# A change to a kernel

A Trainium2 kernel in Tile for eight cores. Each change is traced through the code before it is run; then its result is given, and at the end why.

## The inputs

From the reference program:

~~~python
D_MODEL = 1024
BATCH = 1
SEQ = 256
DEPTH = 2
D_MIX = D_MODEL
HG_HEADS = 4
HG_DK = 128
HG_DV = 128
HG_W = HG_HEADS * HG_DV
HG_CHUNK = 64
NSA_HEADS = 8
NSA_KV_HEADS = 2
NSA_DH = 64
NSA_G = NSA_HEADS // NSA_KV_HEADS
NSA_W = NSA_HEADS * NSA_DH
KV_W = NSA_KV_HEADS * NSA_DH
CMP_BLOCK = 32
CMP_STRIDE = 16
CMP_HIDDEN = 128
SLC_BLOCK = 64
SLC_TOPK = 16
SLC_Q_BLOCK = 64
WINDOW = 512
Q_BLOCK = 128
FORCE_SCORE = 1e4
ROPE_THETA = 500000.0
ROPE_DIM = NSA_DH // 4
PLE_DIM = 256
RMS_EPS = 1e-6
IN_SPLITS = (HG_W,) * 5 + (NSA_W,) + (KV_W,) * 6 + (3 * NSA_HEADS, NSA_W)
IN_COLS = 5 * HG_W + NSA_W + 6 * KV_W + 3 * NSA_HEADS + NSA_W
kernel_name = "hymba_hgrn2_nsa_trunk"
_drawn_inputs = setup_float32
def setup_float32(seed: int = 0) -> dict:
    key = jax.random.key(0)
    ks = jax.random.split(key, 16)
    n = jax.random.normal
    f32 = jnp.float32
    return {
        "x": n(ks[0], (BATCH, SEQ, D_MODEL), f32),
        "p": n(ks[1], (DEPTH, BATCH, SEQ, PLE_DIM), f32),
        "norm_g": 1.0 + 0.05 * n(ks[2], (DEPTH, D_MODEL), f32),
        "w_in": n(ks[3], (DEPTH, D_MODEL, IN_COLS), f32) * D_MODEL ** -0.5,
        "hgrn_lb": 0.5 * n(ks[4], (DEPTH, HG_HEADS * HG_DK), f32),
        "hgrn_onorm_g": 1.0 + 0.05 * n(ks[5], (DEPTH, HG_DV), f32),
        "nsa_qnorm_g": 1.0 + 0.05 * n(ks[6], (DEPTH, NSA_DH), f32),
        "nsa_knorm_g": 1.0 + 0.05 * n(ks[7], (DEPTH, 3, NSA_DH), f32),
        "cmp_pe": 0.1 * n(ks[8], (DEPTH, 2, CMP_BLOCK, NSA_DH), f32),
        "cmp_w1": n(ks[9], (DEPTH, 2, CMP_BLOCK * NSA_DH, CMP_HIDDEN), f32) * (CMP_BLOCK * NSA_DH) ** -0.5,
        "cmp_w2": n(ks[10], (DEPTH, 2, CMP_HIDDEN, NSA_DH), f32) * CMP_HIDDEN ** -0.5,
        "w_out": n(ks[11], (DEPTH, D_MIX, D_MODEL), f32) * (0.5 * D_MIX ** -0.5),
        "ple_norm_g": 1.0 + 0.05 * n(ks[12], (DEPTH, D_MODEL), f32),
        "w_pg": n(ks[13], (DEPTH, D_MODEL, D_MODEL), f32) * D_MODEL ** -0.5,
        "w_pp": n(ks[14], (DEPTH, PLE_DIM, D_MODEL), f32) * (0.5 * PLE_DIM ** -0.5),
    }
def setup_float32(seed=0):
    import zlib
    import numpy as np
    out = dict(_drawn_inputs(seed))
    spreads = {}
    factors = {'norm_g': 3.066,
     'hgrn_onorm_g': 7.117,
     'nsa_qnorm_g': 8.0,
     'nsa_knorm_g': 8.0,
     'cmp_pe': 7.868,
     'ple_norm_g': 24.582}
    for name, (base, spread) in spreads.items():
        noise = np.random.default_rng([zlib.crc32(name.encode()), seed]).standard_normal(out[name].shape)
        drawn = base * np.exp(spread * noise) if base else spread * noise
        out[name] = __import__('jax').numpy.asarray(drawn.astype(out[name].dtype))
    for name, factor in factors.items():
        out[name] = (out[name] * factor).astype(out[name].dtype)
    return out
def setup_inputs():
    return {k: jnp.asarray(v).astype(jnp.bfloat16) for k, v in setup_float32(0).items()}
~~~

## The kernel

This version passes the check below.

~~~python
import numpy as np
import concourse.bass as bass
from concourse import mybir
F32, BF, F16 = mybir.dt.float32, mybir.dt.bfloat16, mybir.dt.float16
AF = mybir.ActivationFunctionType
OP = mybir.AluOpType
AX = mybir.AxisListType
EPS = 1e-6
G8 = [list(range(8))]
ALL = ("core_a", "core_b", "hbm")
LEV = (1, 2, 4, 8, 16, 32)
def input_shard_spec():
    return {"p": (None, None, ALL, None)}
def bc(ap, axis, n):
    a = ap.unsqueeze(axis)
    s = list(a.shape)
    s[axis] = n
    return a.to_broadcast(s)
def custom(ap, off, dims):
    return bass.AP(tensor=ap.tensor, offset=ap.offset + off, ap=[list(ap.ap[0])] + [list(d) for d in dims])
def tables():
    i = np.arange(128)
    ident = np.eye(128, dtype=np.float32)
    lev = [ident]
    s = i[:, None]
    for h in LEV:
        j = np.arange(64)
        t = ((j // h) * 2 * h + h + j % h)[None, :]
        lev.append(((s // (2 * h) == t // (2 * h)) & ((s // h) % 2 == 0)).astype(np.float32))
    h16 = np.concatenate([ident, -ident] + lev, 1).astype(np.float16)
    tri = np.where(i[None, :] <= i[:, None], 0.0, -1e30).astype(np.float32)
    neg1 = np.concatenate([np.zeros((128, 128), np.float32), tri], 1)
    c = np.arange(16)
    q = np.arange(256)
    ok = (16 * c[None, :] + 31 <= q[:, None]) & (c[None, :] < 15)
    cn = np.where(ok, 0.0, -1e30).astype(np.float32)
    cn[:, 15] = -60000.0
    cneg = cn.reshape(2, 128, 16).transpose(1, 0, 2).reshape(128, 32)
    cnegT = np.zeros((128, 256), np.float32)
    cnegT[0:16] = cn.T
    b16 = np.concatenate([ident, neg1, tri.T, cneg, cnegT], 1).astype(mybir.dt.np(BF))
    pos = np.arange(256, dtype=np.float32)
    inv = (np.float32(500000.0) ** (-np.arange(0, 16, 2, dtype=np.float32) / np.float32(16))).astype(np.float32)
    ang = (pos[:, None] * inv[None, :]).astype(np.float32)
    co, si = np.cos(ang), np.sin(ang)
    C = np.concatenate([co, co], 1).reshape(2, 128, 16).transpose(1, 0, 2)
    S = np.concatenate([-si, si], 1).reshape(2, 128, 16).transpose(1, 0, 2)
    blk = (i[:, None] % 32 == i[None, :] % 32).astype(np.float32)
    f32 = np.concatenate([blk, C.reshape(128, 32), S.reshape(128, 32)], 1).astype(np.float32)
    return b16, h16, f32
def kernel(tc, ins, outs):
    nc = tc.nc
    V, A, P, T, SP = nc.vector, nc.scalar, nc.gpsimd, nc.tensor, nc.sync
    b16, h16, f32 = tables()
    tb = nc.inline_tensor(b16, name="tab_b")
    th = nc.inline_tensor(h16, name="tab_h")
    tf = nc.inline_tensor(f32, name="tab_f")
    with tc.sbuf_pool(name="sb", bufs=1) as sb, tc.psum_pool(name="ps", bufs=1) as ps, tc.manual_schedule():
        cnt = [0]
        def S(shape, dt=F32, tag=None):
            cnt[0] += 1
            return sb.tile(list(shape), dt, name=f"s{cnt[0]}", tag=tag or f"s{cnt[0]}")
        def B(i, shape=(128, 512), dt=F32):
            cnt[0] += 1
            return ps.tile(list(shape), dt, name=f"p{cnt[0]}", tag=f"b{i}")
        def mm(out, l, r, st=True, sp=True, tp=None):
            kw = {} if tp is None else {"tile_position": tp}
            return T.matmul(out, lhsT=l, rhs=r, start=st, stop=sp, skip_group_check=True, **kw)
        xs = S([128, 2, 1024], BF)
        X = ins["x"][0].rearrange("(t p) d -> p t d", p=128)
        SP.dma_start(out=xs[:, 0, :], in_=X[:, 0, :])
        A.dma_start(out=xs[:, 1, :], in_=X[:, 1, :])
        ch = S([128, 768], F16)
        A.dma_start(out=ch[:, 0:256], in_=th[:, 0:256])
        idh, nidh, m0 = ch[:, 0:128], ch[:, 128:256], ch[:, 256:384]
        masks = ch[:, 384:768].rearrange("p (l t) -> p l t", l=6)
        var = S([128, 2], F32)
        V.memset(var[:], 1.0)
        A.activation(var[:, 0:1], var[:, 1:2], AF.Square)
        mhalf = S([128, 2], F32)
        P.memset(mhalf[:], -0.5)
        pdm = S([128, 1], F32)
        P.memset(pdm[:], 1.0)
        P.tensor_tensor(pdm[:], pdm[:], mhalf[:, 0:1], OP.pow)
        rows = S([36, 128], BF)
        P.dma_start(out=rows[0:16, :], in_=ins["norm_g"][:, :].rearrange("l (k p) -> (l k) p", p=128))
        P.dma_start(out=rows[16:32, :], in_=ins["ple_norm_g"][:, :].rearrange("l (k p) -> (l k) p", p=128))
        P.dma_start(out=rows[32:34, :], in_=ins["hgrn_onorm_g"][:, :])
        gq = S([128, 2, 64], BF)
        P.dma_start(out=gq[:], in_=ins["nsa_qnorm_g"][:, :].unsqueeze(0).to_broadcast([128, 2, 64]))
        gk = S([128, 2, 192], BF)
        P.dma_start(out=gk[:], in_=ins["nsa_knorm_g"][:, :, :].rearrange("l b d -> l (b d)").unsqueeze(0).to_broadcast([128, 2, 192]))
        pidr = nc.partition_id()
        pid = pidr
        pe_s = S([128, 64], BF)
        P.dma_start(out=pe_s[:], in_=ins["cmp_pe"][:, :, :, :].rearrange("l k t d -> (l k t) d"))
        cw2 = S([128, 4, 64], BF)
        P.dma_start(out=cw2[:], in_=ins["cmp_w2"][:, :, :, :].rearrange("l k h d -> h (l k) d"))
        cb = S([128, 800], BF)
        cf = S([128, 192], F32)
        blk = cf[:, 0:128]
        ropC = cf[:, 128:160].rearrange("p (t c) -> p t c", t=2)
        ropS = cf[:, 160:192].rearrange("p (t c) -> p t c", t=2)
        idb, neg1, triT = cb[:, 0:128], cb[:, 128:384], cb[:, 384:512]
        tri = cb[:, 256:384]
        cneg = cb[:, 512:544].rearrange("p (t c) -> p t c", t=2)
        cnegT = cb[0:16, 544:800]
        junk = S([128, 1024], BF)
        for t in range(2):
            A.activation(junk[:], xs[:, t, :], AF.Square, scale=1.0 / 32, accum_out=var[:, t:t + 1])
        A.dma_start(out=cf[:], in_=tf[:, :])
        A.dma_start(out=cb[:], in_=tb[:, :])
        isN = SP.snap(pid // 4)
        r = SP.snap(pid % 4)
        r2 = SP.snap(r // 2)
        rN = SP.snap(isN * r)
        r2N = SP.snap(isN * r2)
        base = SP.snap((r - rN) * 128)
        wts = [S([128, 8, 664], BF) for _ in range(2)]
        def lin(h0, n0, per):
            return nc.s_assert_within(h0 + isN * (n0 - h0) + base + (rN if per == 128 else r2N) * per, 0, 4376 - per)
        ko = [SP.snap(lin(512 + 64 * j, 3328 + 256 * j, 64)) for j in range(2)]
        lbr = S([2, 128], BF)
        pend = []
        def ldma(dst, src):
            SP.dma_start(out=dst, in_=src)
            pend.append(dst)
            if len(pend) > 3:
                SP.keepalive_nop([SP.lower_ap(pend[-4])])
        of = {}
        def load_w(l):
            W = ins["w_in"][l].rearrange("(k p) n -> p k n", p=128)
            def ld(o, n, src):
                ldma(wts[l][:, :, o:o + n], W[:, :, bass.ds(src, n)])
            for j in range(2):
                ld(128 + 64 * j, 64, ko[j])
            if not of:
                of["q"] = SP.snap(lin(0, 2560, 128))
            ld(0, 128, of["q"])
            if "v" not in of:
                of["v"] = [SP.snap(lin(1024 + 64 * j, 3456 + 256 * j, 64)) for j in range(2)]
            for j in range(2):
                ld(256 + 64 * j, 64, of["v"][j])
            ldma(wts[l][:, :, 384:408], W[:, :, 3840:3864])
            if l == 0:
                SP.dma_start(out=lbr[:], in_=ins["hgrn_lb"][:, bass.ds(r * 128, 128)])
                SP.dma_start(out=ch[:, 256:768], in_=th[:, 256:768])
                of["c"] = [SP.snap(lin(1536 + 64 * j, 3072 + 128 * j, 64)) for j in range(2)]
                of["z"] = SP.snap(lin(2048, 3864, 128))
            for j in range(2):
                ld(408 + 64 * j, 64, of["c"][j])
            if l == 0:
                load_rest(0)
        def load_rest(l):
            W = ins["w_in"][l].rearrange("(k p) n -> p k n", p=128)
            def ldz():
                SP.dma_start(out=wts[l][:, :, 536:664], in_=W[:, :, bass.ds(of["z"], 128)])
            with tc.If(pidr < 4) as c:
                ldz()
            with c.Else():
                load_cw1(l)
                ldz()
        cw1 = [S([128, 32, 128], BF) for _ in range(2)]
        wo = [S([128, 1024], BF), S([128, 8, 1024], BF)]
        wg = [S([128, 8, 1024], BF) for _ in range(2)]
        wp = [S([128, 2, 1024], BF) for _ in range(2)]
        def load_cw1(l):
            for q in range(2):
                for kv in range(2):
                    W = ins["cmp_w1"][l, kv].rearrange("(t d) h -> d t h", d=64)
                    ldma(cw1[l][kv * 64:kv * 64 + 64, 16 * q:16 * q + 16], W[:, 16 * q:16 * q + 16])
        def load_big(dst, src, nk):
            W = src.rearrange("(k p) n -> p k n", p=128)
            for k in range(nk):
                ldma(dst[:, k, :], W[:, k, :])
        load_w(0)
        xo = S([128, 256], BF)
        for j in range(4):
            SP.dma_start(out=xo[32 * j:32 * j + 32, :], in_=ins["x"][0, bass.ds(pid * 32, 32), 256 * j:256 * j + 256])
        psb = S([32, 2, 256], BF)
        SP.dma_start(out=psb[:], in_=ins["p"][:, 0].rearrange("l t e -> t l e"))
        ldma(wo[0][:], ins["w_out"][0, bass.ds(pid * 128, 128), :])
        load_big(wp[0], ins["w_pp"][0], 2)
        load_big(wg[0], ins["w_pg"][0], 8)
        load_w(1)
        oneh = S([128, 128], F16)
        epsc = S([128, 1], F32)
        ones1 = S([128, 1], F32)
        o128 = S([128, 1], BF)
        KT = S([128, 2, 2, 256], F16)
        kcB = S([128, 2, 16], F16)
        VCB = S([64, 128], F16)
        P16 = S([128, 2, 2, 32], F16)
        ec = S([128, 2, 2, 16], F32)
        Vv = S([128, 2, 2, 65], F16)
        KC = [S([128, 288], F16) for _ in range(2)]
        jb = B(6, (128, 512))
        def warm(n, w=256):
            for _ in range(n):
                mm(jb[:, 0:w], ch[:, 0:128], ch[:, 0:w])
        dx = S([128, 2, 128], F16)
        hg0 = S([128, 8, 8, 32], F16)
        gcol = S([128, 34], F32)
        pt = B(7, (128, 34))
        V.memset(oneh[:], 1.0)
        V.memset(epsc[:], EPS)
        V.memset(ones1[:], 1.0)
        V.memset(o128[:], 1.0 / 128)
        V.memset(KT[:], 0.0)
        V.memset(kcB[:], 0.0)
        V.memset(VCB[:], 0.0)
        V.memset(P16[:], 0.0)
        V.memset(ec[:], 1e-30)
        V.memset(Vv[:], 1.0)
        vn = V.snap(pidr % 4 * 2)
        warm(6)
        xT = [[B(2 * t + i, (128, 4, 128)) for i in range(2)] for t in range(2)]
        vare = S([128, 2], F32)
        for t in range(2):
            V.tensor_scalar(vare[:, t:t + 1], var[:, t:t + 1], EPS, None, OP.add)
            P.tensor_tensor(vare[:, t:t + 1], vare[:, t:t + 1], mhalf[:, 0:1], OP.pow)
            V.tensor_scalar(dx[:, t, :], idh, vare[:, t:t + 1], None, OP.mult)
            if t == 0:
                mm(pt[:], rows[0:34, :], idh[0:34, 0:34])
                warm(2, 128)
                V.tensor_copy(gcol[:], pt[:])
            for k in range(8):
                mm(xT[t][k // 4][:, k % 4, :], xs[:, t, k * 128:k * 128 + 128], dx[:, t, :])
        for t in range(2):
            for i in range(2):
                if t == 0 and i == 1:
                    for k in range(4, 8):
                        A.activation(hg0[:, k, 0:4, :].rearrange("p r c -> p (r c)"), xT[0][1][:, k - 4, :], AF.Copy, scale=gcol[:, k:k + 1])
                else:
                    V.tensor_tensor(hg0[:, 4 * i:4 * i + 4, 4 * t:4 * t + 4, :].rearrange("p k r c -> p k (r c)"), xT[t][i][:], bc(gcol[:, 4 * i:4 * i + 4], 2, 128), OP.mult)
        def setup_late():
            pl = B(5, (128, 2), BF)
            T.transpose(pl[:], lbr[:], idb[0:2, 0:2])
            lbt = S([128, 2], F32)
            V.tensor_copy(lbt[:], pl[:])
            lbc = S([128, 4], F32)
            P.memset(lbc[:, 0:2], 0.5)
            dl = S([128, 1], F32)
            P.tensor_tensor(dl[:], lbt[:, 1:2], lbt[:, 0:1], OP.subtract)
            A.activation(dl[:], dl[:], AF.Tanh, scale=0.5)
            P.tensor_scalar(lbc[:, 3:4], dl[:], -0.25, 0.25, OP.mult, OP.add)
            P.tensor_scalar(lbc[:, 2:3], lbc[:, 3:4], -1.0, 1.0, OP.mult, OP.add)
            nb = S([128, 2], F32)
            P.tensor_scalar(nb[:, 0:1], lbc[:, 1:2], -1.0, None, OP.mult)
            P.tensor_scalar(nb[:, 1:2], lbc[:, 3:4], -1.0, None, OP.mult)
            return lbc, nb
        Gv = S([128, 2, 4, 64], F32)
        for l in range(2):
            P.tensor_scalar(Gv[:, l, 0:2, :], bc(gq[:, l, :], 1, 2), 0.125, None, OP.mult)
            P.tensor_copy(Gv[:, l, 2:4, :], gk[:, l, 64:192].rearrange("p (b d) -> p b d", b=2))
        gkc = S([16, 2, 64], F32)
        P.tensor_scalar(gkc[:], gk[0:16, :, 0:64], 0.5, None, OP.mult)
        gon4 = S([128, 2], F32)
        P.tensor_scalar(gon4[:], gcol[:, 32:34], 0.25, None, OP.mult)
        def pe_setup():
            pp_ = B(7, (128, 128), BF)
            T.transpose(pp_[0:64, :], pe_s[:], idb)
            for l in range(2):
                for kv in range(2):
                    A.activation(KC[l][kv * 64:kv * 64 + 64, 256:288], pp_[0:64, l * 64 + kv * 32:l * 64 + kv * 32 + 32], AF.Copy)
        lbs = []
        def odd(ap, h):
            return ap.rearrange("p (b two c) -> p b two c", two=2, c=h)[:, :, 1, :]
        def hgrn(l, hg, yT):
            w = wts[l]
            if l == 0:
                lbs.append(setup_late())
            lbc, nb = lbs[0]
            def hk(k):
                return hg[:, k].rearrange("p r c -> p (r c)")
            def ht(k, t):
                return hg[:, k, 4 * t:4 * t + 4].rearrange("p r c -> p (r c)")
            fq = B(0, (128, 2, 256))
            qp = B(1, (128, 256))
            for k in range(8):
                mm(fq[:, 0, :], w[:, k, 128:256], hk(k), k == 0, k == 7)
            for k in range(8):
                mm(qp[:], w[:, k, 0:128], hk(k), k == 0, k == 7)
            ft = S([128, 256], F32, "hft")
            A.activation(ft[:], fq[:, 0, :], AF.Tanh, scale=0.5)
            tot = S([128, 512], F32, "htot")
            QK = S([128, 2, 256], F16, "hqk")
            V.tensor_scalar(tot[:, 0:256], ft[:], lbc[:, 2 * l + 1:2 * l + 2], lbc[:, 2 * l:2 * l + 1], OP.mult, OP.add)
            A.activation(QK[:, 1, :], ft[:], AF.Identity, scale=nb[:, l:l + 1], bias=lbc[:, 2 * l + 1:2 * l + 2])
            V.tensor_tensor(QK[:, 0, :], qp[:], tot[:, 0:256], OP.mult)
            q0 = S([128, 256], F16, "hq0")
            A.activation(q0[:], qp[:], AF.Copy)
            offs = {}
            o, n, h = 0, 256, 1
            while h <= 64:
                offs[h] = o
                if h < 64:
                    P.tensor_tensor(tot[:, o + n:o + n + n // 2], tot[:, o:o + n:2], tot[:, o + 1:o + n:2], OP.mult)
                o, n, h = o + n, n // 2, h * 2
            vp = B(4, (128, 2, 128))
            v = S([128, 2, 128], F16, "hv")
            def vproj(t):
                for k in range(8):
                    mm(vp[:, t, :], ht(k, t), w[:, k, 256:384], k == 0, k == 7)
            gz = B(5, (128, 2, 256))
            fill = [(j, k) for j in (1, 0) for k in range(8)]
            def gzproj(n):
                for _ in range(n):
                    if fill:
                        j, k = fill.pop(0)
                        mm(gz[:, j, :], w[:, k, 408 + j * 128:536 + j * 128], hk(k), k == 0, k == 7)
            gm0 = S([128, 2, 128], F16, "hgm0")
            gm = S([128, 6, 2, 64], F16, "hgm")
            gm7 = S([64, 2, 64], F16, "hgm7")
            gm8 = S([128, 128], F16, "hgm8")
            def gmat(i, n=64):
                return B(2 + i % 2, (128, 2, n))
            def update(h):
                nb_ = 256 // (2 * h)
                dst = custom(QK[:], h, [[256 - h, 2], [2 * h, nb_], [1, h]])
                mul = custom(tot[:], offs[h], [[1, 2], [2, nb_], [0, h]])
                V.tensor_tensor(dst, dst, mul, OP.mult)
            def G(i, h):
                g = gmat(i)
                for t in range(2):
                    mm(g[:, t, :].rearrange("p (b c) -> p b c", c=h), QK[:, 1, t * 128:t * 128 + 128], odd(QK[:, 0, t * 128:t * 128 + 128], h))
                return g
            oT = B(7, (128, 256))
            def PV(i, h):
                for t in range(2):
                    mm(odd(oT[:, t * 128:t * 128 + 128], h), v[:, t, :], gm[:, i, t, :].rearrange("p (b c) -> p b c", c=h), False, False)
            vproj(0)
            g0 = gmat(0, 128)
            g = G(1, 1)
            for t in range(2):
                mm(g0[:, t, :], QK[:, 1, t * 128:t * 128 + 128], q0[:, t * 128:t * 128 + 128])
            vproj(1)
            A.activation(v[:], vp[:], AF.Copy)
            update(1)
            V.tensor_tensor(gm0[:], g0[:], bc(m0, 1, 2), OP.mult)
            z16 = S([128, 256], F32, "hz")
            tz = S([128, 2, 256], F32, "htz")
            for i in range(6):
                h = LEV[i]
                gn = G(i + 2, 2 * h)
                V.tensor_tensor(gm[:, i], g[:], bc(masks[:, i, :], 1, 2), OP.mult)
                if i < 4:
                    gzproj(4)
                if i == 1:
                    A.activation(z16[:], gz[:, 1, :], AF.Copy, scale=gon4[:, l:l + 1])
                if i == 3:
                    A.activation(tz[:], gz[:], AF.Tanh, scale=0.5)
                    A.activation(tz[:], tz[:], AF.Identity, bias=ones1[:])
                    P.tensor_tensor(z16[:], tz[:, 1, :], z16[:], OP.mult)
                    P.tensor_tensor(z16[:], tz[:, 0, :], z16[:], OP.mult)
                if i == 0:
                    for t in range(2):
                        mm(oT[:, t * 128:t * 128 + 128], v[:, t, :], gm0[:, t, :], t == 0, False)
                else:
                    PV(i - 1, LEV[i - 1])
                update(2 * h)
                g = gn
            A.activation(gm7[:], g[0:64], AF.Copy)
            gx = B(0, (128, 128))
            mm(gx[:], QK[:, 1, 0:128], QK[:, 0, 128:256])
            A.activation(gm8[:], gx[:], AF.Copy)
            PV(5, 32)
            for t in range(2):
                mm(odd(oT[:, t * 128:t * 128 + 128], 64)[:, 0, :], v[0:64, t, :], gm7[:, t, :], False, t == 0)
            mm(oT[:, 128:256], v[:, 0, :], gm8[:], False, True)
            sq = S([128, 256], BF, "hsq")
            A.activation(sq[:], oT[:], AF.Square)
            y1 = S([128, 256], F32, "hy1")
            V.tensor_tensor(y1[:], oT[:], z16[:], OP.mult)
            vq = B(2, (128, 2))
            for t in range(2):
                mm(vq[:, t:t + 1], sq[:, t * 128:t * 128 + 128], o128[:])
            ro = S([128, 2], F32, "hro")
            V.tensor_scalar(ro[:], vq[:], EPS, None, OP.add)
            P.tensor_tensor(ro[:], ro[:], mhalf[:], OP.pow)
            dg = S([128, 2, 128], F16, "hdg")
            for t in range(2):
                V.tensor_scalar(dg[:, t, :], idh, ro[:, t:t + 1], None, OP.mult)
            vr = B(3, (128, 256))
            mm(vr[:], oneh[:], dg[:].rearrange("p t q -> p (t q)"))
            V.tensor_tensor(yT[:].rearrange("p s t -> p (s t)"), y1[:], vr[:], OP.mult)
        def nsa(l, hg, yT):
            w = wts[l]
            def hk(k):
                return hg[:, k].rearrange("p r c -> p (r c)")
            def ht(k, t):
                return hg[:, k, 4 * t:4 * t + 4].rearrange("p r c -> p (r c)")
            dmy = S([128, 1], F32, "ndmy")
            A.activation(dmy[:], epsc[:], AF.Tanh)
            tk = [B(t, (128, 408)) for t in range(2)]
            czs, hh_, kps = [], [], []
            usq = S([128, 2, 4, 64], F32, "nusq")
            rs = S([128, 2, 4], F32, "nrs")
            UG = S([128, 2, 4, 64], F16, "nug")
            t1 = S([128, 2, 4, 16], F32, "nt1")
            t2 = S([128, 2, 4, 16], F32, "nt2")
            NR = S([128, 2, 6, 64], F16, "nNR")
            QT = S([128, 2, 256], F16, "nqt")
            gtf = S([128, 2, 24], F32, "ngtf")
            gt = S([128, 2, 6], F32, "ngt")
            def proj(t, a, b):
                for k in range(8):
                    mm(tk[t][:, a:b], ht(k, t), w[:, k, a:b], k == 0, k == 7)
            def czproj(bank):
                cz = B(bank, (128, 256))
                for k in range(8):
                    mm(cz[:], w[:, k, 408:536], hk(k), k == 0, k == 7)
                A.activation(KC[l][:, 0:256], cz[:], AF.Copy)
            def s1(t):
                A.activation(usq[:, t].rearrange("p v d -> p (v d)"), tk[t][:, 0:256], AF.Square, scale=0.125)
                V.tensor_tensor(UG[:, t], tk[t][:, 0:256].rearrange("p (v d) -> p v d", v=4), Gv[:, l], OP.mult)
            def s2(t):
                V.tensor_reduce(rs[:, t], usq[:, t], AX.X, OP.add)
                V.tensor_scalar(rs[:, t], rs[:, t], EPS, None, OP.add)
                swp = custom(UG[:, t], 8, [[64, 4], [-8, 2], [1, 8]])
                sa = (t2[:, t].rearrange("p v (a b) -> p v a b", a=2), swp, bc(ropS[:, t, :].rearrange("p (a b) -> p a b", a=2), 1, 4), OP.mult)
                if t == 0:
                    P.tensor_tensor(*sa)
                P.tensor_tensor(rs[:, t], rs[:, t], bc(mhalf[:, 0], 1, 4), OP.pow)
                return sa
            def s3(t, sa):
                V.tensor_tensor(t1[:, t], UG[:, t, :, 0:16], bc(ropC[:, t, :], 1, 4), OP.mult)
                if t == 1:
                    V.tensor_tensor(*sa)
                V.tensor_tensor(t1[:, t], t1[:, t], t2[:, t], OP.add)
                V.tensor_tensor(NR[:, t, 2:6, 16:64], UG[:, t, :, 16:64], bc(rs[:, t], 2, 48), OP.mult)
                V.tensor_tensor(NR[:, t, 2:6, 0:16], t1[:, t], bc(rs[:, t], 2, 16), OP.mult)
                (P if t else V).tensor_tensor(NR[:, t, 0:2], UG[:, t, 0:2, :], bc(rs[:, t, 0:2], 2, 64), OP.mult)
            def vgate(t):
                A.activation(Vv[:, t, :, 0:64], tk[t][:, 256:384].rearrange("p (b d) -> p b d", b=2), AF.Copy)
                A.activation(gtf[:, t], tk[t][:, 384:408], AF.Tanh, scale=0.5)
            kT, qT = [None] * 2, [None] * 2
            def trans(t):
                kT[t] = B(4 - 2 * t, (128, 2, 128))
                qT[t] = B(5 - t, (128, 2, 128))
                for hh in range(2):
                    for b in range(2):
                        mm(kT[t][hh * 64:hh * 64 + 64, b, :], NR[:, t, 4 + b, :], idh, tp=(0, hh * 64))
                mm(qT[t][:, 0, :], NR[:, t, 2:4, :].rearrange("p v d -> p (v d)"), idh)
                mm(qT[t][:, 1, :], NR[:, t, 0:2, :].rearrange("p v d -> p (v d)"), idh)
            def evac_k(t):
                for hh in range(2):
                    sl = slice(hh * 64, hh * 64 + 64)
                    A.activation(KT[sl, :, hh, t * 128:t * 128 + 128], kT[t][sl], AF.Copy)
            def conv(a, b):
                if a == 0:
                    hh_.extend([B(3, (128, 17)), B(7, (128, 17))])
                for j in range(a, b):
                    for kv in range(2):
                        sl = slice(kv * 64, kv * 64 + 64)
                        mm(hh_[kv][:], cw1[l][sl, j, :], KC[l][sl, j:j + 257:16], j == 0, j == 31)
            hc = S([128, 2, 17], F32, "nhc")
            ub = S([128, 2, 15], F32, "nub")
            ut = S([128, 2, 15], F32, "nut")
            hs = S([128, 2, 15], F16, "nhs")
            ksq = S([16, 64], F32, "nksq")
            kss = S([16, 1], F32, "nkss")
            kc1 = S([16, 64], F32, "nkc1")
            kcn = S([16, 64], F16, "nkcn")
            tz = S([128, 256], F32, "ntz")
            zz = S([128, 256], F32, "nzz")
            mx = S([128, 2, 4], F32, "nmx")
            dN = S([128, 2, 4, 128], F16, "ndN")
            mc = S([128, 2, 2], F32, "nmc")
            dcm = S([128, 2, 2], F32, "ndcm")
            PTC = S([64, 256], F16, "nPTC")
            den = S([128, 2, 4], F32, "nden")
            ow = S([128, 2, 4, 64], F16, "now")
            PT = [S([128, 4, 128], F16, f"nPT{i}") for i in range(3)]
            def hidden():
                for kv in range(2):
                    A.activation(hc[:, kv, :], hh_[kv][:], AF.Copy)
                eng = V if l == 0 else P
                eng.tensor_tensor(ub[:], hc[:, :, 0:15], bc(hc[:, :, 16], 2, 15), OP.add)
            def hidden2():
                A.activation(ut[:], ub[:], AF.Tanh, scale=0.5)
            def hidden3():
                V.scalar_tensor_tensor(hs[:], ut[:], 1.0, ub[:], OP.add, OP.mult)
            def kproj():
                kp = B(7, (128, 128))
                mm(kp[0:15, 0:64], hs[:, 0, :], cw2[:, 2 * l, :])
                mm(kp[0:15, 64:128], hs[:, 1, :], cw2[:, 2 * l + 1, :])
                mm(kp[32:47, 64:128], hs[:, 1, :], cw2[:, 2 * l + 1, :], tp=(0, 32))
                kps.append(kp)
            def kstat():
                kp = kps[0]
                A.activation(ksq[0:15], kp[0:15, 0:64], AF.Square, scale=1.0 / 16, accum_out=kss[0:15])
            def kstat2():
                kp = kps[0]
                (V if l == 0 else P).tensor_scalar(kss[0:15], kss[0:15], EPS, None, OP.add)
                P.tensor_tensor(kss[0:15], kss[0:15], mhalf[0:15, 0:1], OP.pow)
                A.activation(VCB[0:15, 0:64], kp[0:15, 64:128], AF.Copy, scale=0.5)
                A.activation(VCB[32:47, 64:128], kp[32:47, 64:128], AF.Copy, scale=0.5)
            def knorm():
                V.scalar_tensor_tensor(kcn[0:15], kps[0][0:15, 0:64], kss[0:15], gkc[0:15, l, :], OP.mult, OP.mult)
            def ktrans():
                kcT = B(7, (128, 16))
                for hh in range(2):
                    mm(kcT[hh * 64:hh * 64 + 64, 0:15], kcn[0:15], idh[0:15, 0:15], tp=(0, hh * 64))
                for hh in range(2):
                    sl = slice(hh * 64, hh * 64 + 64)
                    if l == 0:
                        V.tensor_copy(kcB[sl, hh, 0:15], kcT[sl, 0:15])
                    else:
                        A.activation(kcB[sl, hh, 0:15], kcT[sl, 0:15], AF.Copy)
            def cscore():
                Sc = B(7, (128, 2, 2, 16))
                for t in range(2):
                    mm(Sc[:, t], idb, bc(cneg[:, t], 1, 2), t == 0, False)
                    mm(Sc[:, t], QT[:, 1, t * 128:t * 128 + 128], kcB[:], False, True)
                V.tensor_reduce(mc[:], Sc[:], AX.X, OP.max)
                V.tensor_tensor(ec[:, :, :, 0:15], Sc[:, :, :, 0:15], bc(mc[:], 3, 15), OP.subtract)
                A.activation(ec[:, :, :, 0:15], ec[:, :, :, 0:15], AF.Exp)
            def cweight():
                V.tensor_reduce(dcm[:], ec[:], AX.X, OP.add)
                V.reciprocal(dcm[:], dcm[:])
                V.tensor_tensor(dcm[:], gt[:, :, 0:2], dcm[:], OP.mult)
                V.tensor_tensor(P16[:, :, :, 0:15], ec[:, :, :, 0:15], bc(dcm[:], 3, 15), OP.mult)
            def ctrans():
                pc = B(7, (64, 2, 128))
                for t in range(2):
                    mm(pc[:, t], P16[:, t].rearrange("p h c -> p (h c)"), idh)
                A.activation(PTC[:], pc[:].rearrange("p t q -> p (t q)"), AF.Copy)
            def gates():
                V.tensor_scalar(gt[:].rearrange("p t (b h) -> p t b h", b=3), gtf[:].rearrange("p t (b e) -> p t b e", b=3)[:, :, :, bass.ds(vn, 2)], 1.0, None, OP.add)
            def norm(t):
                V.reciprocal(den[:, t], om[t][:, :, 64])
                V.tensor_tensor(den[:, t], gt[:, t, 2:6], den[:, t], OP.mult)
                V.tensor_tensor(ow[:, t], om[t][:, :, 0:64], bc(den[:, t], 2, 64), OP.mult)
            def zproj(bank):
                nz = B(bank, (128, 256))
                for k in range(8):
                    mm(nz[:], w[:, k, 536:664], hk(k), k == 0, k == 7)
                A.activation(tz[:], nz[:], AF.Tanh, scale=0.5)
                A.activation(zz[:], nz[:], AF.Copy)
            def zpool():
                P.tensor_scalar(tz[:], tz[:], 1.0, None, OP.add)
                P.tensor_tensor(zz[:], tz[:], zz[:], OP.mult)
            proj(0, 0, 256)
            s1(0)
            sa0 = s2(0)
            proj(1, 0, 256)
            proj(0, 256, 408)
            s1(1)
            sa1 = s2(1)
            s3(0, sa0)
            proj(1, 256, 408)
            if l == 0:
                pe_setup()
            else:
                czproj(2)
            vgate(0)
            trans(0)
            evac_k(0)
            A.activation(QT[:, :, 0:128], qT[0][:], AF.Copy)
            vgate(1)
            s3(1, sa1)
            S0 = B(5, (128, 4, 128))
            if l == 0:
                czproj(7)
            else:
                conv(0, 14)
            mm(S0[:], idb, bc(tri, 1, 4), True, False)
            for b in range(2):
                mm(S0[:, 2 * b:2 * b + 2, :], QT[:, 0, 0:128], KT[:, b, :, 0:128], False, b == 1)
            trans(1)
            evac_k(1)
            V.tensor_reduce(mx[:, 0, :], S0[:], AX.X, OP.max)
            P.tensor_tensor(dN[:, 0, 0:2, :], bc(nidh, 1, 2), bc(mx[:, 0, 0:2], 2, 128), OP.mult)
            V.tensor_copy(QT[:, :, 128:256], qT[1][:])
            S1 = [B(b, (128, 2, 256)) for b in range(2)]
            for b in range(2):
                mm(S1[b][:], idb, bc(neg1, 1, 2), True, False)
            if l == 1:
                conv(14, 32)
                hidden()
            for b in range(2):
                mm(S1[b][:], QT[:, 0, 128:256], KT[:, b], False, True)
            V.tensor_reduce(mx[:, 1, 0:2], S1[0][:], AX.X, OP.max)
            A.activation(dN[:, 0, 2, :], nidh, AF.Copy, scale=mx[:, 0, 2:3])
            if l == 1:
                hidden2()
                hidden3()
            A.activation(dN[:, 0, 3, :], nidh, AF.Copy, scale=mx[:, 0, 3:4])
            V.tensor_reduce(mx[:, 1, 2:4], S1[1][:], AX.X, OP.max)
            for j in range(4):
                V.tensor_scalar(dN[:, 1, j, :], nidh, mx[:, 1, j:j + 1], None, OP.mult)
            ST = [B(2, (128, 4, 128)), B(3, (128, 4, 128)), B(4, (128, 4, 128))]
            def smm(i):
                kt, qt = ((0, 0), (0, 1), (1, 1))[i]
                if kt == qt:
                    mm(ST[i][:], idb, bc(triT, 1, 4), True, False)
                for j in range(4):
                    mm(ST[i][:, j, :], KT[:, j // 2, j % 2, kt * 128:kt * 128 + 128], QT[:, 0, qt * 128:qt * 128 + 128], kt != qt and j == 0, False)
            def expo(i):
                mm(ST[i][:], oneh[:], dN[:, 1 if i else 0], False, True)
                A.activation(PT[i][:], ST[i][:], AF.Exp)
            om = [B(5, (128, 4, 65)), B(4, (128, 4, 65))]
            yps = B(2, (128, 256))
            def om0():
                for j in range(4):
                    mm(om[0][:, j, :], PT[0][:, j, :], Vv[:, 0, j // 2, :], j == 0, True)
            def om1():
                for j in range(4):
                    mm(om[1][:, j, :], PT[1][:, j, :], Vv[:, 0, j // 2, :], j == 0, False)
                for j in range(4):
                    mm(om[1][:, j, :], PT[2][:, j, :], Vv[:, 1, j // 2, :], False, True)
            def ymm(t):
                sl = slice(t * 128, t * 128 + 128)
                for b in range(2):
                    mm(yps[:, sl], ow[:, t, 2 * b:2 * b + 2, :].rearrange("p h d -> p (h d)"), idh, t == 0 and b == 0, False)
            gates()
            smm(0)
            expo(0)
            smm(1)
            smm(2)
            if l == 1:
                kproj()
                kstat()
                kstat2()
                zproj(0)
                expo(1)
                knorm()
                zpool()
                om0()
                expo(2)
                ktrans()
                norm(0)
                cscore()
                om1()
                ymm(0)
                cweight()
                ctrans()
                norm(1)
                ymm(1)
            else:
                warm(3)
                expo(1)
                om0()
                conv(0, 32)
                norm(0)
                hidden()
                hidden2()
                hidden3()
                expo(2)
                kproj()
                kstat()
                kstat2()
                zproj(0)
                om1()
                knorm()
                ktrans()
                zpool()
                cscore()
                norm(1)
                ymm(0)
                ymm(1)
                warm(2)
                cweight()
                ctrans()
            warm(1)
            mm(yps[:], VCB[:], PTC[:], False, True)
            for t in range(2):
                sl = slice(t * 128, t * 128 + 128)
                V.scalar_tensor_tensor(yT[:].rearrange("p s t -> p (s t)")[:, sl], yps[:, sl], 0.25, zz[:, sl], OP.mult, OP.mult)
        def exchange(dst, src, pattern, **kw):
            with tc.collective(replica_groups=G8, shared_outs=[dst], sems=1) as cc:
                (s,) = cc.sems
                n = cc.remote_dma_broadcast_einops(dst, src, remote_sem=s, **{kw.get("kind", "repeat"): pattern})
                cc.wait_inc(s, n, acquire=[dst])
        def ctile(j):
            return slice(32 * j, 32 * j + 32)
        def colmm(bank, lhs, rhs, n):
            o = B(bank, (128, 256))
            for k in range(n):
                for j in range(4):
                    mm(o[ctile(j), :], lhs(k), rhs(k, j), k == 0, k == n - 1, tp=(0, 32 * j))
            return o
        def var_of(x, scale):
            vs = S([128, 1], F32)
            A.activation(junk[:, 0:256], x, AF.Square, scale=1.0 / 32, accum_out=vs[:])
            q = B(3, (128, 1))
            mm(q[:], blk, vs[:])
            v_ = S([128, 1], F32)
            V.tensor_scalar(v_[:], q[:], EPS, scale, OP.add, OP.mult if scale else OP.bypass)
            P.tensor_tensor(v_[:], v_[:], mhalf[:, 0:1], OP.pow)
            return v_
        def gains(o):
            return gcol[:, o:o + 8].rearrange("p (g f) -> p f g", f=2).unsqueeze(3).to_broadcast([128, 2, 4, 32])
        hg = hg0
        hres = xo
        for l in range(2):
            yT = S([128, 8, 32], F16)
            with tc.If(pidr < 4) as c:
                hgrn(l, hg, yT)
            with c.Else():
                nsa(l, hg, yT)
            if l == 0:
                hpart = S([128, 8, 256], F16)
                for c4 in range(4):
                    pb = B(c4, (128, 2, 256))
                    for s2 in range(2):
                        for j in range(4):
                            mm(pb[ctile(j), s2, :], yT[:, 2 * c4 + s2, :], wo[0][:, 256 * j:256 * j + 256], tp=(0, 32 * j))
                    if c4 % 2:
                        A.activation(hpart[:, 2 * c4:2 * c4 + 2, :], pb[:], AF.Copy)
                    else:
                        V.tensor_copy(hpart[:, 2 * c4:2 * c4 + 2, :], pb[:])
                hrec = S([128, 8, 256], F16)
                exchange(hrec[:], hpart[:], "R p S f -> S p R f", kind="rearrange")
                SP.keepalive_nop([SP.lower_ap(hrec[:, 0, 0:1])])
                load_rest(1)
            else:
                hrec = S([128, 8, 32], F16)
                exchange(hrec[:], yT[:], "R p S f -> S p R f", kind="rearrange")
            dmt = S([128, 1], F32)
            A.activation(dmt[:], epsc[:], AF.Tanh)
            ppt = B(4, (128, 2, 32), BF)
            for e in range(2):
                T.transpose(ppt[:, e, :], psb[:, l, e * 128:e * 128 + 128], idb[0:32, 0:32])
            pT = S([128, 2, 32], BF)
            V.tensor_copy(pT[:], ppt[:])
            pq = colmm(5, lambda k: pT[:, k, :], lambda k, j: wp[l][:, k, 256 * j:256 * j + 256], 2)
            pph = S([128, 256], F32)
            A.activation(pph[:], pq[:], AF.Copy, scale=0.5)
            hpp = S([128, 256], F32)
            P.tensor_tensor(hpp[:], pph[:], hres[:], OP.add)
            warm(7, 512)
            if l == 0:
                po = B(0, (128, 256))
                for k in range(8):
                    mm(po[:], idh, hrec[:, k, :], k == 0, k == 7)
            else:
                po = colmm(0, lambda k: hrec[:, k, :], lambda k, j: wo[1][:, k, 256 * j:256 * j + 256], 8)
            h16 = S([128, 256], F16)
            V.tensor_tensor(h16[:], po[:], hres[:], OP.add)
            eT = B(1, (128, 2, 128), F16)
            for f in range(2):
                T.transpose(eT[:, f, :], h16[:, f * 128:f * 128 + 128], idh)
            hT = S([128, 2, 4, 32], F16)
            V.tensor_tensor(hT[:], eT[:].rearrange("p f (g c) -> p f g c", g=4), gains(16 + 8 * l), OP.mult)
            hp = S([128, 256], F32)
            V.tensor_tensor(hp[:], po[:], hpp[:], OP.add)
            rh = var_of(h16[:], 4.0)
            pg = colmm(2, lambda k: hT[:, k % 2, k // 2, :], lambda k, j: wg[l][:, k, 256 * j:256 * j + 256], 8)
            gg = S([128, 256], F32)
            A.activation(gg[:], pg[:], AF.Tanh, scale=rh[:])
            V.tensor_tensor(gg[:], gg[:], pph[:], OP.mult)
            if l == 0:
                h2 = S([128, 256], F16)
                V.tensor_tensor(h2[:], gg[:], hp[:], OP.add)
                warm(5, 512)
                hg = S([128, 8, 8, 32], F16)
                hn = S([128, 4, 2, 32], F16)
                rn = var_of(h2[:], None)
                h2f = S([128, 256], F32)
                dn = S([128, 128], F16)
                V.tensor_scalar(dn[:], idh, rn[:], None, OP.mult)
                warm(3, 512)
                e2 = B(1, (128, 2, 128))
                for f in range(2):
                    mm(e2[:, f, :], h2[:, f * 128:f * 128 + 128], dn[:])
                V.tensor_tensor(hn[:].rearrange("p g f c -> p f g c"), e2[:].rearrange("p f (g c) -> p f g c", g=4), gains(8), OP.mult)
                warm(7, 512)
                exchange(hg[:], hn[:].rearrange("p g f c -> p (g f) c"), "R p k c -> S p k R c")
                P.tensor_tensor(h2f[:], gg[:], hp[:], OP.add)
                hres = h2f
                SP.keepalive_nop([SP.lower_ap(hg[:, 0, 0, 0:1])])
                load_big(wo[1], ins["w_out"][1], 8)
                load_big(wp[1], ins["w_pp"][1], 2)
                load_big(wg[1], ins["w_pg"][1], 8)
            else:
                of = S([128, 256], BF)
                V.tensor_tensor(of[:], gg[:], hp[:], OP.add)
                fin = S([128, 8, 256], BF)
                exchange(fin[:], of[:], "R p f -> S p R f")
                for j in range(4):
                    eng = SP if j % 2 == 0 else A
                    eng.dma_start(out=outs[0][0].rearrange("(r t) d -> t r d", t=32)[:, :, 256 * j:256 * j + 256], in_=fin[ctile(j)])
~~~

## The check

Each version is built for the chip and then run in the instruction-level simulator with its race detector on. The run must end, and the outputs must be finite and agree with the reference within bounds. A version can fail by a data race, a semaphore race, a deadlock, NaN or inf, wrong values, a read of memory that it has not written, or a refusal by the build. The simulator fills memory that was never written with NaN and refuses most reads of bytes that still belong to an earlier tile. Tile gives a tile its slot at its first write; tiles of one tag take their slots in the order in which the code first writes them, while other ready work may be reordered; a deadlock over slots is found when the kernel is built.

## Change 1, to the kernel above

~~~diff
--- before.py
+++ after.py
@@ -137,6 +137,13 @@
             if not of:
                 of["q"] = SP.snap(lin(0, 2560, 128))
             ld(0, 128, of["q"])
+            if l == 0:
+                load_wb(0)
+                load_rest(0)
+        def load_wb(l):
+            W = ins["w_in"][l].rearrange("(k p) n -> p k n", p=128)
+            def ld(o, n, src):
+                ldma(wts[l][:, :, o:o + n], W[:, :, bass.ds(src, n)])
             if "v" not in of:
                 of["v"] = [SP.snap(lin(1024 + 64 * j, 3456 + 256 * j, 64)) for j in range(2)]
             for j in range(2):
@@ -149,8 +156,6 @@
                 of["z"] = SP.snap(lin(2048, 3864, 128))
             for j in range(2):
                 ld(408 + 64 * j, 64, of["c"][j])
-            if l == 0:
-                load_rest(0)
         def load_rest(l):
             W = ins["w_in"][l].rearrange("(k p) n -> p k n", p=128)
             def ldz():
@@ -158,14 +163,14 @@
             with tc.If(pidr < 4) as c:
                 ldz()
             with c.Else():
-                load_cw1(l)
+                load_cw1(l, (0, 1) if l == 0 else (1,))
                 ldz()
         cw1 = [S([128, 32, 128], BF) for _ in range(2)]
         wo = [S([128, 1024], BF), S([128, 8, 1024], BF)]
         wg = [S([128, 8, 1024], BF) for _ in range(2)]
         wp = [S([128, 2, 1024], BF) for _ in range(2)]
-        def load_cw1(l):
-            for q in range(2):
+        def load_cw1(l, qs=(0, 1)):
+            for q in qs:
                 for kv in range(2):
                     W = ins["cmp_w1"][l, kv].rearrange("(t d) h -> d t h", d=64)
                     ldma(cw1[l][kv * 64:kv * 64 + 64, 16 * q:16 * q + 16], W[:, 16 * q:16 * q + 16])
@@ -449,7 +454,7 @@
                     A.activation(KT[sl, :, hh, t * 128:t * 128 + 128], kT[t][sl], AF.Copy)
             def conv(a, b):
                 if a == 0:
-                    hh_.extend([B(3, (128, 17)), B(7, (128, 17))])
+                    hh_.extend([B(3 if l else 1, (128, 17)), B(7, (128, 17))])
                 for j in range(a, b):
                     for kv in range(2):
                         sl = slice(kv * 64, kv * 64 + 64)
@@ -504,10 +509,7 @@
                     mm(kcT[hh * 64:hh * 64 + 64, 0:15], kcn[0:15], idh[0:15, 0:15], tp=(0, hh * 64))
                 for hh in range(2):
                     sl = slice(hh * 64, hh * 64 + 64)
-                    if l == 0:
-                        V.tensor_copy(kcB[sl, hh, 0:15], kcT[sl, 0:15])
-                    else:
-                        A.activation(kcB[sl, hh, 0:15], kcT[sl, 0:15], AF.Copy)
+                    V.tensor_copy(kcB[sl, hh, 0:15], kcT[sl, 0:15])
             def cscore():
                 Sc = B(7, (128, 2, 2, 16))
                 for t in range(2):
@@ -532,12 +534,15 @@
                 V.reciprocal(den[:, t], om[t][:, :, 64])
                 V.tensor_tensor(den[:, t], gt[:, t, 2:6], den[:, t], OP.mult)
                 V.tensor_tensor(ow[:, t], om[t][:, :, 0:64], bc(den[:, t], 2, 64), OP.mult)
-            def zproj(bank):
-                nz = B(bank, (128, 256))
-                for k in range(8):
-                    mm(nz[:], w[:, k, 536:664], hk(k), k == 0, k == 7)
-                A.activation(tz[:], nz[:], AF.Tanh, scale=0.5)
-                A.activation(zz[:], nz[:], AF.Copy)
+            nzs = [None]
+            def zproj(a, b):
+                if a == 0:
+                    nzs[0] = B(0, (128, 256))
+                for k in range(a, b):
+                    mm(nzs[0][:], w[:, k, 536:664], hk(k), k == 0, k == 7)
+            def zact():
+                A.activation(tz[:], nzs[0][:], AF.Tanh, scale=0.5)
+                A.activation(zz[:], nzs[0][:], AF.Copy)
             def zpool():
                 P.tensor_scalar(tz[:], tz[:], 1.0, None, OP.add)
                 P.tensor_tensor(zz[:], tz[:], zz[:], OP.mult)
@@ -545,26 +550,29 @@
             s1(0)
             sa0 = s2(0)
             proj(1, 0, 256)
+            s1(1)
+            if l == 1:
+                czproj(2)
             proj(0, 256, 408)
-            s1(1)
             sa1 = s2(1)
             s3(0, sa0)
             proj(1, 256, 408)
             if l == 0:
                 pe_setup()
-            else:
-                czproj(2)
             vgate(0)
+            if l == 1:
+                vgate(1)
             trans(0)
             evac_k(0)
             A.activation(QT[:, :, 0:128], qT[0][:], AF.Copy)
-            vgate(1)
+            if l == 0:
+                vgate(1)
             s3(1, sa1)
             S0 = B(5, (128, 4, 128))
             if l == 0:
                 czproj(7)
             else:
-                conv(0, 14)
+                conv(0, 20)
             mm(S0[:], idb, bc(tri, 1, 4), True, False)
             for b in range(2):
                 mm(S0[:, 2 * b:2 * b + 2, :], QT[:, 0, 0:128], KT[:, b, :, 0:128], False, b == 1)
@@ -577,7 +585,7 @@
             for b in range(2):
                 mm(S1[b][:], idb, bc(neg1, 1, 2), True, False)
             if l == 1:
-                conv(14, 32)
+                conv(20, 32)
                 hidden()
             for b in range(2):
                 mm(S1[b][:], QT[:, 0, 128:256], KT[:, b], False, True)
@@ -614,22 +622,23 @@
                 sl = slice(t * 128, t * 128 + 128)
                 for b in range(2):
                     mm(yps[:, sl], ow[:, t, 2 * b:2 * b + 2, :].rearrange("p h d -> p (h d)"), idh, t == 0 and b == 0, False)
-            gates()
             smm(0)
-            expo(0)
-            smm(1)
-            smm(2)
             if l == 1:
                 kproj()
                 kstat()
+                expo(0)
+                smm(1)
+                smm(2)
                 kstat2()
-                zproj(0)
+                zproj(0, 8)
                 expo(1)
-                knorm()
-                zpool()
                 om0()
                 expo(2)
+                knorm()
                 ktrans()
+                zact()
+                zpool()
+                gates()
                 norm(0)
                 cscore()
                 om1()
@@ -639,27 +648,33 @@
                 norm(1)
                 ymm(1)
             else:
-                warm(3)
+                expo(0)
+                smm(1)
+                smm(2)
+                conv(0, 16)
                 expo(1)
-                om0()
-                conv(0, 32)
-                norm(0)
+                conv(16, 32)
                 hidden()
                 hidden2()
                 hidden3()
+                gates()
+                om0()
+                norm(0)
                 expo(2)
+                zproj(0, 4)
                 kproj()
                 kstat()
                 kstat2()
-                zproj(0)
                 om1()
+                norm(1)
+                zproj(4, 8)
                 knorm()
                 ktrans()
+                zact()
                 zpool()
-                cscore()
-                norm(1)
                 ymm(0)
                 ymm(1)
+                cscore()
                 warm(2)
                 cweight()
                 ctrans()
@@ -714,7 +729,9 @@
                 hrec = S([128, 8, 256], F16)
                 exchange(hrec[:], hpart[:], "R p S f -> S p R f", kind="rearrange")
                 SP.keepalive_nop([SP.lower_ap(hrec[:, 0, 0:1])])
-                load_rest(1)
+                load_wb(1)
+                with tc.If(pidr > 3):
+                    load_cw1(1, (0,))
             else:
                 hrec = S([128, 8, 32], F16)
                 exchange(hrec[:], yT[:], "R p S f -> S p R f", kind="rearrange")
@@ -730,7 +747,7 @@
             A.activation(pph[:], pq[:], AF.Copy, scale=0.5)
             hpp = S([128, 256], F32)
             P.tensor_tensor(hpp[:], pph[:], hres[:], OP.add)
-            warm(7, 512)
+            warm(6, 512)
             if l == 0:
                 po = B(0, (128, 256))
                 for k in range(8):
@@ -754,23 +771,24 @@
             if l == 0:
                 h2 = S([128, 256], F16)
                 V.tensor_tensor(h2[:], gg[:], hp[:], OP.add)
-                warm(5, 512)
+                warm(3, 512)
                 hg = S([128, 8, 8, 32], F16)
                 hn = S([128, 4, 2, 32], F16)
                 rn = var_of(h2[:], None)
-                h2f = S([128, 256], F32)
                 dn = S([128, 128], F16)
                 V.tensor_scalar(dn[:], idh, rn[:], None, OP.mult)
-                warm(3, 512)
+                warm(2, 512)
                 e2 = B(1, (128, 2, 128))
                 for f in range(2):
                     mm(e2[:, f, :], h2[:, f * 128:f * 128 + 128], dn[:])
                 V.tensor_tensor(hn[:].rearrange("p g f c -> p f g c"), e2[:].rearrange("p f (g c) -> p f g c", g=4), gains(8), OP.mult)
                 warm(7, 512)
                 exchange(hg[:], hn[:].rearrange("p g f c -> p (g f) c"), "R p k c -> S p k R c")
+                h2f = S([128, 256], F32)
                 P.tensor_tensor(h2f[:], gg[:], hp[:], OP.add)
                 hres = h2f
                 SP.keepalive_nop([SP.lower_ap(hg[:, 0, 0, 0:1])])
+                load_rest(1)
                 load_big(wo[1], ins["w_out"][1], 8)
                 load_big(wp[1], ins["w_pp"][1], 2)
                 load_big(wg[1], ins["w_pg"][1], 8)
~~~

### Trace

1. The hunks in order.
   - `load_w` is cut after the q columns. The rest becomes `load_wb` (wts columns 256:384, 384:408, 408:536, and for layer 0 `lbr`, `ch[:, 256:768]` and the c and z snaps).
   - `load_rest(1)` now loads only q-half 1 of `cw1[1]`. `load_cw1` takes `qs`.
   - `conv` takes bank 1 instead of 3 in layer 0.
   - `ktrans` copies on VectorE in both layers.
   - `zproj` is split into `zproj(a, b)` and `zact()`, bank 0.
   - `s1(1)`, `czproj(2)` and `vgate(1)` move. The layer 1 conv split becomes 20/12.
   - The tail of `nsa` is reordered in both layers, with `gates` later.
   - After the first exchange come `load_wb(1)` and a `tc.If(pidr > 3)` holding `load_cw1(1, (0,))`. `load_rest(1)` moves behind the second exchange.
   - Warm counts shrink, and the `h2f` tile is created later.

2. Names. Does `load_wb` exist when it is called, and are its offsets set?
   - `load_w(0)` is called after `load_big`, so all the helpers are defined.
   - Layer 0 runs `load_wb(0)` and then `load_rest(0)`. `of["v"]`, `of["c"]` and `of["z"]` are snapped inside `load_wb(0)`, outside any If, and `ldz` reads `of["z"]` afterwards.
   - `load_w(1)` issues k0, k1 and q only.
   - The tile assignment `of = S([128, 256], BF)` comes at the end of layer 1. `load_wb(1)` and `load_rest(1)` both run during layer 0, when `of` is still the dict.

3. Coverage of `wts[1]`. Columns 0:256 come from `load_w(1)`, 256:536 from `load_wb(1)` (256+64+64, 384:408, 408+128) and 536:664 from `ldz` in either branch of `load_rest(1)`. All 664 columns are written before layer 1's `proj`, `czproj` or `zproj` in trace order, and in `hgrn` before `vproj` (256:384) and `gzproj` (408:664).

4. Coverage of `cw1[1]`. It has 32 taps.
   - `load_cw1(1, (0,))` writes 0:16 for kv 0 and 1 under `pidr > 3`.
   - `load_rest(1)` runs `qs = (1,)` in the Else of `pidr < 4`, which writes 16:32.
   - The two conditions select the same cores, 4 to 7, and only those run `nsa`. `conv(0, 20)` reads taps 0 to 19, and both DMAs precede it in the trace.
   - Layer 0 passes `(0, 1)`, so `cw1[0]` is whole.

5. The throttle `SP.keepalive_nop([SP.lower_ap(pend[-4])])`. Can it name something unwritten or from later?
   - The first `ldma` of `load_wb(1)` appends v0, and pend[-4] is k0 of layer 1.
   - In the new If, the first append gives pend[-4] = the 384:408 slice after v0, v1, g, c0, c1 (the list ends g, c0, c1, cw). The second gives c0.
   - In the later Else the first append gives c1 or a neighbour, and the second gives the first cw1 half, written in the earlier If on the same cores.
   - Below core 4 the Else is skipped, but `load_big(wo[1])` may still name a `cw1[1]` slice whose DMA that core did not issue. `ldma(wo[0][:], ...)` had the same form after the layer 0 Else. How Tile settles counts at the end of an If is not printed, so no fault can be shown from the lines.

6. Bank 1 in layer 0. Who holds it when `hh_[0]` is first written?
   - The order is `tk[1]`, then `S1[1]`, then `hh_[0]`.
   - The last reader of `S1[1]` is `V.tensor_reduce(mx[:, 1, 2:4], S1[1][:], ...)`, traced before `smm(0)`.
   - `hidden` reads `hh_[0]`, and bank 1 is next written by `pb` with c4 = 1, after the If.
   - Moving off bank 3 is required: `conv(0, 16)` comes while `ST[1]` in bank 3 is filled by `smm(1)` and still unread until `expo(1)`. With bank 1 there is no slot cycle.

7. Bank 7 in layer 0. The order is `pp_` (read by `pe_setup`), cz (read into KC), `hh_[1]` from conv, kp, kcT, Sc, pc. `hidden` precedes `kproj`. `knorm`, the last reader of kp, precedes `ktrans`. The copies into `kcB` precede `cscore`, and `cscore`'s subtract precedes `ctrans`. Each reader lies before the next tile's first write.

8. Bank 7 in layer 1. `hidden` and `hidden3` run before `smm(0)`, so `kproj` finds `hs` written. kp then lives across `expo(0)`, `kstat2`, `zproj(0, 8)`, `expo(1)`, `om0` and `expo(2)`, none of which uses bank 7. `knorm` then reads it, and `ktrans` follows.

9. Bank 0 and the split accumulation. In layer 0 `zproj(0, 4)` starts nz with k = 0. Next come kp (bank 7) and om[1] (bank 4), then k = 4 to 7. The Trainium skill (the PSUM page) says a starting matmul clears bits only in its own bank and quadrants, and neither intruder touches bank 0. `S1[0]` was reduced earlier. `zact` reads after k = 7 in both orders, and `zpool` follows it.

10. The conv accumulation in layer 0 is broken by `expo(1)`, which writes bank 3. Groups in banks 1 and 7 stay intact. In layer 1 taps 20 to 31 resume after `S0` (5), `trans(1)` (2, 4) and `S1` (0, 1), clear of banks 3 and 7.

11. `czproj(2)` in layer 1 now precedes `proj(0, 256, 408)`. Bank 2's previous user is pg, read by Tanh in the layer 0 tail. kT[1] takes bank 2 in `trans(1)`, after cz is copied. `S1` still comes after both tk readers: `vgate(1)` sits even earlier, and after `proj(1, 256, 408)`. `s1(1)` reads columns 0:256 finished by `proj(1, 0, 256)`. The later start in the same bank clears bits, not data.

12. Banks 2, 4 and 5 in the tail. yps is first written by `ymm(0)`, after `expo(0)` has read ST[0]. om[1] follows `expo(2)`, which reads ST[2]. om[0] follows S0's reduce. In layer 0 both `ymm` calls follow `norm(0)` and `norm(1)`, and only the first has start set. The final VCB product still closes the sum.

13. `gates()` moves later. Its input `gtf` comes from both `vgate` calls. Its readers `norm(0)`, `norm(1)` and `cweight` follow it in both branches, so `gt` is written before use.

14. Operand legality. `V.tensor_copy(kcB[sl, hh, 0:15], kcT[sl, 0:15])` reads one PSUM input and writes fp16 to SBUF, which VectorE may do. kcT's 15 columns are written on both 64-partition halves. `h2f` is filled from `gg` and `hp`, which are not rewritten in layer 0 after `h2` is formed, and is read only as `hres`.

15. SP order. `load_rest(1)` follows the keepalive on `hg`, so its DMAs start after the second exchange. Layer 1 needs z and the second conv half, and merely waits for them. Nothing in that exchange depends on these loads, so no cycle forms.

16. Weighing. No printed line gives a missing write, a reversed slot or a broken sum. The riskiest new access is `hh_[0]` in bank 1, closed by the `S1[1]` reduce before it and `hidden` before `pb`. Next is the split `cw1[1]` load under a second If, closed by equal conditions and disjoint halves. The remaining doubt is builder handling of that If and of registers held longer. The forecast is that the version passes.

Verdict before the run: it passes the check (chance of passing: 82 in 100).

### Result

The version passed the check.

## Why change 1 passed

A near version deadlocked:

~~~text
concourse.bass_interp.DeadlockException: Deadlock detected!
Tile p136_728 (needed by I-730, InstMatmult from kernel.py::68) is waiting for a slot of tag 'b3' of pool 'ps' (bufs=1); all of that tag's slots are held by p131_707.
If the tiles on a line above must be live at the same time, raise bufs= for their tag or give some of them another tag.
Core 0, ins I-731, InstMatmult from kernel.py::68 deadlocked waiting for instruction I-730, InstMatmult from kernel.py::68 to start in instruction I-731
Core 0, ins I-732, InstMatmult from kernel.py::68 deadlocked waiting for instruction I-731, InstMatmult from kernel.py::68 to start in instruction I-732
~~~

From that version to this one (the hunks that bear on the fault; 7 others are left out):

~~~diff
--- before.py
+++ after.py
@@ -450,5 +455,5 @@
             def conv(a, b):
                 if a == 0:
-                    hh_.extend([B(3, (128, 17)), B(7, (128, 17))])
+                    hh_.extend([B(3 if l else 1, (128, 17)), B(7, (128, 17))])
                 for j in range(a, b):
                     for kv in range(2):
~~~

The weakest place is layer 0's `nsa` tail. `smm(1)` starts the group of `ST[1]` in bank 3, and `conv(0, 16)` follows before `expo(1)`, whose `A.activation(PT[i][:], ST[i][:], AF.Exp)` is the last reader of `ST[1]`. The line that keeps it right is `hh_.extend([B(3 if l else 1, (128, 17)), B(7, (128, 17))])`: in layer 0 the first convolution tile takes bank 1, whose holder `S1[1]` was already reduced by `V.tensor_reduce(mx[:, 1, 2:4], S1[1][:], AX.X, OP.max)`. Layer 1 may keep bank 3, because `hidden()` empties it before `smm(1)`.

The near version had `B(3, (128, 17))` in both layers. Its message says p136_728 waits for tag 'b3', held by p131_707. Counting every `S` and `B` call of the printed code from the top gives these numbers: layer 0's `ST[1]` is 131, then come `ST[2]`, two `om` tiles and `yps`, and `hh_[0]` is 136. The matmul waits for a slot freed only after `expo(1)`, which is queued behind it on TensorE.

The rule comes from the message and the code: one slot per tag (`bufs=1`), and a tile that must be written before the holder's last reader can run never gets it. The passing kernel used bank 3 too, but `conv(0, 32)` stood after `expo(1)` there.

The trace in hindsight. The forecast was right. Step 6 decided it: it named bank 1's former holder and its last reader, and said that bank 3 would still hold `ST[1]` unread until `expo(1)`. That is the cycle in the near version's message. One clause of step 8 is false: it lists `kstat2` among the calls that do not use bank 7, but `kstat2` reads kp there to fill `VCB`. It takes no new tile of that tag, so the step's conclusion stands. The recount agrees: pend[-4] is the layer 1 k0 slice at the first `load_wb(1)` load, `cw1[1]` taps split 0:16 and 16:32, and `trans(1)` uses banks 2 and 4. Step 5 left open how Tile settles counts at the end of an If; it rested on lines not printed, and the pass settles it for this simulator and build only. The chip was not run.

To carry over. When a matmul group is moved between another tile's first write and its last reader in an in-order schedule, check that the moved group's PSUM tag is not the one that tile holds, separately for each layer or branch.
